# A change to a kernel

A Trainium2 kernel in Tile. Each change is traced through the code before it is run; then its result is given, and at the end why.

## The inputs

From the reference program:

~~~python
D_MODEL = 1024
BATCH = 1
SEQ = 512
DEPTH = 2
MLA_HEADS = 4
MLA_Q_LORA = 384
MLA_KV_LORA = 256
MLA_NOPE_DIM = 128
MLA_ROPE_DIM = 64
MLA_V_DIM = 128
MLA_WIDTH = MLA_HEADS * MLA_V_DIM
ROPE_THETA = 10000.0
Q_BLOCK = 128
MLSTM_HEADS = 4
MLSTM_HEAD_DIM = 64
MLSTM_WIDTH = MLSTM_HEADS * MLSTM_HEAD_DIM
MLSTM_CONV = 5
MLSTM_CHUNK = 64
FNET_GROUPS = 4
FNET_GROUP_DIM = 64
FNET_WIDTH = FNET_GROUPS * FNET_GROUP_DIM
MIX_WIDTH = MLA_WIDTH + MLSTM_WIDTH + FNET_WIDTH
IN_SPLITS = (MLA_Q_LORA, MLA_KV_LORA, MLA_ROPE_DIM, MLSTM_WIDTH, MLSTM_WIDTH, MLSTM_WIDTH, 4 * MLSTM_HEADS, FNET_WIDTH)
D_IN = MLA_Q_LORA + MLA_KV_LORA + MLA_ROPE_DIM + 3 * MLSTM_WIDTH + 4 * MLSTM_HEADS + FNET_WIDTH
D_FF = 2816
PLE_DIM = 256
EPS = 1e-6
kernel_name = 'hybrid_mla_mlstm_fnet_macaron_encoder'
~~~

The reference program's inputs, by name, type and shape:

~~~text
x: float32 [1, 512, 1024]
p: float32 [2, 1, 512, 256]
positions: int32 [1, 512]
ffn1_norm: float32 [2, 1024]
ffn1_w_gate: float32 [2, 1024, 2816]
ffn1_w_up: float32 [2, 1024, 2816]
ffn1_w_down: float32 [2, 2816, 1024]
mix_norm: float32 [2, 1024]
w_in: float32 [2, 1024, 1744]
mla_q_norm: float32 [2, 384]
mla_w_uq: float32 [2, 384, 768]
mla_kv_norm: float32 [2, 256]
mla_w_ukv: float32 [2, 256, 1024]
mlstm_conv_w: float32 [2, 5, 256]
mlstm_conv_b: float32 [2, 256]
mlstm_w_q: float32 [2, 4, 64, 64]
mlstm_w_k: float32 [2, 4, 64, 64]
mlstm_i_bias: float32 [2, 2, 4]
mlstm_f_bias: float32 [2, 2, 4]
mlstm_head_norm: float32 [2, 256]
mlstm_skip: float32 [2, 256]
fnet_w: float32 [2, 4, 64, 64]
fnet_b: float32 [2, 256]
w_out: float32 [2, 1024, 1024]
ffn2_norm: float32 [2, 1024]
ffn2_w_gate: float32 [2, 1024, 2816]
ffn2_w_up: float32 [2, 1024, 2816]
ffn2_w_down: float32 [2, 2816, 1024]
ple_gate_norm: float32 [2, 1024]
ple_w_gate: float32 [2, 1024, 1024]
ple_w_proj: float32 [2, 256, 1024]
ple_post_norm: float32 [2, 1024]
final_norm: float32 [1024]
~~~

## The kernel

This version passes the check below. Parts that the changes do not touch are left out, as marked.

~~~python
import math
from contextlib import ExitStack
import numpy as np
import concourse.bass as bass
import concourse.tile as tile
from concourse import mybir
from concourse._compat import with_exitstack
F32 = mybir.dt.float32
F32R = mybir.dt.float32r
I32 = mybir.dt.int32
AF = mybir.ActivationFunctionType
ALU = mybir.AluOpType
AX = mybir.AxisListType
P = 128
L = 2
D = 1024
T = 512
NT = T // P
NK = D // P
DFF = 2816
NF = DFF // P
QL = 384
KVL = 256
NH = 4
PLE = 256
EPS = 1e-6
HALF = T // 2
LEAD = 5
H = T // 2
PLAIN = 3
PLAIN0 = 4
GROUPS = (5, 4, 4, 4, 5)
NA = max(GROUPS) + 1
QD = 6
NB = HALF + 2
CHUNK = 8 * P
MLA_SCALE = (128 + 64) ** -0.5
_G = {}
# ... lines 39 to 43 left out
GW = _off
NG = L * GW + 8
C_ID = 0
C_ID2 = C_ID + P
C_DFT = C_ID2 + 64
C_INV = C_DFT + 2 * P
C_SGN = C_INV + 1
C_N = C_SGN + 1
TWO_PI = 2.0 * math.pi
# ... lines 53 to 55 left out
CH = {}
_n = 0
def _chunks(name, count):
    global _n
    CH[name] = _n
    _n += count
_chunks("f1gu", 2 * NF)
_chunks("f1d", NF)
_chunks("inN", 3)
_chunks("inT", 10)
# ... lines 66 to 73 left out
_chunks("proj", 2)
_chunks("gate", 8)
NCH = _n
@with_exitstack
def trunk(ctx: ExitStack, tc, xT, pT, pos, W, gains, cst, dftc, out):
    nc = tc.nc
    pools = lambda name, bufs, **kw: ctx.enter_context(tc.tile_pool(name=name, bufs=bufs, **kw))
# ... lines 81 to 83 left out
    wp = pools("wp", 3)
    sp = pools("sp", 2)
    ps = pools("ps", 4, space=bass.MemoryType.PSUM)
    def bank(tag="ps"):
        return ps.tile([P, T], F32, tag=tag, name=tag)
    mm = nc.tensor.matmul
    V, S, G = nc.vector, nc.scalar, nc.gpsimd
    gv = cp.tile([P, NG], F32, name="gv")
    nc.gpsimd.dma_start(gv, gains)
    cs = cp.tile([P, C_N], F32, name="cs")
    ident = cs[:, C_ID:C_ID + P]
    ones = cp.tile([P, 1], F32, name="ones")
    V.memset(ones, 1.0)
    ident2 = cp.tile([P, 64], F32R, name="ident2")
    def late_constants():
        S.copy(ident2, cs[:, C_ID2:C_ID2 + 64])
    def gcol(l, name, i=0):
        o, _ = _G[name]
        c = l * GW + o + i
        return gv[:, c:c + 1]
    def lo_of(lo, x, hi):
        V.tensor_tensor(lo, x, hi.bitcast(F32), op=ALU.subtract)
    def split(hi, lo, x):
        S.copy(hi, x)
        lo_of(lo, x, hi)
    ahead = {}
    def stream(l, c, width=CHUNK):
        if (l, c) in ahead:
            return ahead.pop((l, c))
        raw = wp.tile([P, width], F32, tag="wraw", name="wraw", bufs=2)
        nc.sync.dma_start(raw, W[l, c, :, 0:width])
        hi = wp.tile([P, width], F32R, tag="whi", name="whi")
        lo = wp.tile([P, width], F32R, tag="wlo", name="wlo")
        split(hi, lo, raw)
        return hi, lo
    def stream_pieces(l, c, n):
        raw = wp.tile([P, CHUNK], F32, tag="wraw", name="wraw", bufs=2)
        hi = wp.tile([P, CHUNK], F32R, tag="whi", name="whi")
        lo = wp.tile([P, CHUNK], F32R, tag="wlo", name="wlo")
        for i in range(n):
            b = slice(i * CHUNK // n, (i + 1) * CHUNK // n)
            nc.sync.dma_start(raw[:, b], W[l, c, :, b])
            split(hi[:, b], lo[:, b], raw[:, b])
            yield hi, lo
    def mm3(o, wh, wl, xh, xl, first, last):
        mm(o, wh, xh, start=first, stop=False)
        mm(o, wh, xl, start=False, stop=False)
        mm(o, wl, xh, start=False, stop=last)
    def rsqrt(y, v, n):
        s = sp.tile([P, n], I32, tag="rs_i", name="rs_i")
        V.tensor_single_scalar(s, v.bitcast(I32), 1, op=ALU.arith_shift_right)
        g = sp.tile([P, n], I32, tag="rs_g", name="rs_g")
        V.tensor_scalar(g, s, -1.0, 1597463007.0, op0=ALU.mult, op1=ALU.add)
        g = g.bitcast(F32)
        for i in range(3):
            a = sp.tile([P, n], F32, tag="rs_a", name="rs_a")
            V.scalar_tensor_tensor(a, g, -0.5, g, op0=ALU.mult, op1=ALU.mult)
            V.tensor_tensor(a, a, v, op=ALU.mult)
            t = y if i == 2 else sp.tile([P, n], F32, tag="rs_y", name="rs_y")
            V.scalar_tensor_tensor(t, a, 1.5, g, op0=ALU.add, op1=ALU.mult)
            g = t
    class Norm:
        def __init__(self, n):
            self.n, self.acc, self.sqs = n, None, []
        def square(self, x):
            if self.acc is None:
                self.acc = sp.tile([P, T], F32, tag="sqacc", name="sqacc")
                S.activation(self.acc, x, AF.Square)
                self.sqs.append(None)
            else:
                sq = sp.tile([P, T], F32, tag="sq", name="sq", bufs=1)
                S.activation(sq, x, AF.Square)
                self.sqs.append(sq)
        def sum(self):
            sq = self.sqs.pop(0)
            if sq is not None:
                V.tensor_tensor(self.acc, self.acc, sq, op=ALU.add)
        def add(self, x):
            self.square(x)
            self.sum()
        def tok(self, by=None, pt=None):
            pt = bank("pm") if pt is None else pt
            for c in range(NT):
                mm(pt[:, c:c + 1], self.acc[:, c * P:(c + 1) * P], ones, start=True, stop=True)
            var = sp.tile([P, NT], F32, tag="var", name="var")
            r = sp.tile([P, NT], F32, tag="rtok", name="rtok", bufs=4)
            if by is None:
                V.tensor_scalar(var, pt[:, 0:NT], 1.0 / self.n, EPS, op0=ALU.mult, op1=ALU.add)
            else:
                V.scalar_tensor_tensor(var, pt[:, 0:NT], 1.0 / self.n, by, op0=ALU.mult, op1=ALU.mult)
                V.tensor_tensor(var, var, by, op=ALU.mult)
                V.tensor_scalar(var, var, EPS, None, op0=ALU.add)
            rsqrt(r, var, NT)
            if by is not None:
                V.tensor_tensor(r, r, by, op=ALU.mult)
            return r
        def bc(self, r, scale=1.0, pb=None):
            pb = bank("pm") if pb is None else pb
            for c in range(NT):
                nc.tensor.transpose(pb[:, c * P:(c + 1) * P], r[:, c:c + 1].to_broadcast([P, P]), ident)
            rb = sp.tile([P, T], F32, tag="rbc", name="rbc", bufs=3)
            S.activation(rb, pb, AF.Copy, scale=scale)
            return rb
    cosT = cp.tile([P, T], F32, name="cosT")
    sinT = cp.tile([P, T], F32, name="sinT")
    def rope_tables():
        def tile(tag, dt=F32, bufs=None):
            return sp.tile([P, T], dt, tag=tag, name="rope", bufs=bufs)
# ... lines 192 to 207 left out
        for m, cc in ((k1, _c1), (k0, _c1), (k1, _c2), (k0, _c2), (k, _c3)):
            V.scalar_tensor_tensor(r, m, -cc, r, op0=ALU.mult, op1=ALU.add)
        V.tensor_scalar(r, r, math.pi, -math.pi, op0=ALU.min, op1=ALU.max)
        yield
        sn = tile("sq", bufs=1)
# ... lines 213 to 219 left out
    h = hp.tile([P, NK, T], F32, name="h")
    class Stage:
        def __init__(self, g):
            self.g, self.norm = g, Norm(D)
            self.hi, self.lo = [None] * NK, [None] * NK
        def chunk(self, m, norm=True):
            self.high(m, norm)
            self.low(m, norm)
        def high(self, m, norm=True):
            xh = xp.tile([P, T], F32R, tag="xh", name="xh", bufs=NK)
            S.activation(xh, h[:, m], AF.Copy, scale=self.g(m))
            self.hi[m] = xh
            if norm:
                self.norm.square(h[:, m])
        def low(self, m, norm=True):
            xl = xp.tile([P, T], F32R, tag="xl", name="xl", bufs=NK)
            V.scalar_tensor_tensor(xl, h[:, m], self.g(m), self.hi[m].bitcast(F32), op0=ALU.mult, op1=ALU.subtract)
            self.lo[m] = xl
            if norm:
                self.norm.sum()
        def tok(self):
            self.rt = self.norm.tok()
        def bc(self):
            self.rb = self.norm.bc(self.rt)
    def blocks(o, hi, lo, st, base=0, ks=range(NK)):
        for k in ks:
            b = slice((base + k) * P, (base + k + 1) * P)
            mm3(o, hi[:, b], lo[:, b], st.hi[k], st.lo[k], k == 0, k == NK - 1)
    def ffn(l, cgu, cd, st, nxt, first=False):
        with tc.tile_pool(name="ap", bufs=1) as ap, tc.manual_schedule():
            items, clock = [], [0.0]
            def item(us, run, tasks=()):
                items.append((clock[0], run, tasks))
                clock[0] += us
            def tile(tag, bufs, shape, dt=F32):
                return ap.tile([P] + shape, dt, tag=tag, name=tag, bufs=bufs)
            def qd(name="qd", dt=F32):
                return tile("qd", QD, [T], dt)
            def qa():
                return tile("qa", 4, [T])
            def pw():
                return tile("pw", 6, [2, T], F32R)
            LAST = NF - GROUPS[-1]
            acts = {}
            def act(f):
                if f not in acts:
                    acts[f] = tile("ah", NA, [T], F32R), tile("al", NA, [T], F32R)
                return acts[f]
            class Chunk:
                def __init__(self, c):
                    self.c, self.raw, self.hi, self.lo = c, None, None, None
                    if (l, c) in ahead:
                        self.hi, self.lo = ahead.pop((l, c))
                def load(self):
                    if self.raw is None and self.hi is None:
                        self.raw = wp.tile([P, CHUNK], F32, tag="wraw", name="wraw", bufs=2)
                        nc.sync.dma_start(self.raw, W[l, self.c])
                def high(self, n=1):
                    if self.hi is None:
                        self.load()
                        self.hi = wp.tile([P, CHUNK], F32R, tag="whi", name="whi")
                        for i in range(n):
                            b = slice(i * CHUNK // n, (i + 1) * CHUNK // n)
                            S.copy(self.hi[:, b], self.raw[:, b])
                def low(self):
                    if self.lo is None:
                        self.high()
                        self.lo = wp.tile([P, CHUNK], F32R, tag="wlo", name="wlo")
                        lo_of(self.lo, self.raw, self.hi)
                def tasks(self, n=1, lead=12.0):
                    def prep():
                        self.high(n)
                        self.low()
                    return [(lead + 6.0, self.load), (lead, prep)]
            np0 = PLAIN0 if first else PLAIN
            Th, Tl = [], []
            xgs, ts, side = {}, {}, []
            def step():
                for x in list(side):
                    if next(x, None) is None:
                        side.remove(x)
            def gated(f):
                ps2 = pairs[f]
                t = qa()
                V.tensor_tensor(t, ps2[0], st.rb, op=ALU.mult)
                S.activation(t, t, AF.Silu)
                yield True
                V.tensor_tensor(t, ps2[1], t, op=ALU.mult)
                ah, al = act(f)
                S.copy(ah, t)
                yield True
                lo_of(al, t, ah)
            def quarters(i):
                xg = xgs[i] = tile("pw", 6, [2, T])
                for j in range(2):
                    S.activation(xg[:, j], h[:, i + 4 * j], AF.Copy, scale=st.g(i + 4 * j))
                t = ts[i] = tile("pw", 6, [4, H])
                b11, b12, b22 = xg[:, 0, 0:H], xg[:, 0, H:T], xg[:, 1, H:T]
                G.tensor_tensor(t[:, 0], b11, b12, op=ALU.subtract)
                G.tensor_tensor(t[:, 1], b22, b12, op=ALU.subtract)
            def combined(i):
                xg, t = xgs.pop(i), ts[i]
                V.scalar_tensor_tensor(t[:, 2], t[:, 0], -1.0, xg[:, 1, H:T], op0=ALU.mult, op1=ALU.subtract)
                V.scalar_tensor_tensor(t[:, 3], t[:, 2], -1.0, xg[:, 1, 0:H], op0=ALU.mult, op1=ALU.subtract)
            def combined_high(i):
                Th.append(tile("th", 4, [4, H], F32R))
                S.copy(Th[i], ts[i])
            def combined_low(i):
                Tl.append(tile("tl", 4, [4, H], F32R))
                lo_of(Tl[i], ts.pop(i), Th[i])
            def gate(f):
                side.append(gated(f))
                next(side[-1])
            pairs = []
            chunks = [Chunk(cgu + n) for n in range(2 * np0)]
            norm_bank = []
            def tok():
                norm_bank.append(bank("pm"))
                st.rt = st.norm.tok(pt=norm_bank[0])
            def bc():
                st.rb = st.norm.bc(st.rt, pb=norm_bank[0])
            def plain(n, ks=range(NK)):
                if n % 2 == 0 and 0 in ks:
                    pairs.append((bank("ps"), bank("pm")))
                blocks(pairs[n // 2][n % 2], chunks[n].hi, chunks[n].lo, st, ks=ks)
            def beside(n):
                if n + 2 < 2 * np0:
                    chunks[n + 2].high()
                if n + 1 < 2 * np0:
                    chunks[n + 1].low()
            def opening(n):
                def run():
# ... lines 352 to 356 left out
                    if 0 <= i - 1 < 4:
                        combined(i - 1)
                        combined_high(i - 1)
                    step()
                    for f in {5: (0, 1), 6: (2,), 7: (3,)}.get(n, ()):
                        gate(f)
                    if 0 <= i - 1 < 4:
                        combined_low(i - 1)
# ... lines 365 to 374 left out
                chunks[2].low()
                quarters(0)
                quarters(1)
                for i in range(2):
                    combined(i)
                    combined_high(i)
                for i in range(2):
                    combined_low(i)
                tok()
                chunks[3].high()
            def later(n):
                def run():
                    plain(n)
                    beside(n)
                    if n == 2:
                        quarters(2)
                        quarters(3)
                    if n in (2, 3):
                        combined(n)
                        combined_high(n)
                    step()
                    if n > 2:
                        gate(n - 3)
                    if n in (2, 3):
                        combined_low(n)
                    if n == 2:
                        bc()
                return run
            loads = lambda n: [(18.0, chunks[n].load)]
            if first:
                for n in range(2 * np0):
                    item(5.6, opening(n), loads(n))
            else:
                def prepare():
                    for n in range(2):
                        chunks[n].high()
                        chunks[n].low()
                item(11.2, opening2, [(19.0, lambda: (chunks[0].load(), chunks[1].load())), (18.0, prepare)])
                for n in range(2, 2 * np0):
                    item(5.6, later(n), loads(n))
            U = {}
            def parts(u, src):
                p = U[u]["w", src] = pw()
                S.copy(p[:, 0], U[u][src])
                lo_of(p[:, 1], U[u][src], p[:, 0])
            def load(u, name, half, add=None):
                up = W[l, cgu + 2 * u + 1]
                gate = W[l, cgu + 2 * u]
                def dma():
                    U[u][name] = qd()
                    nc.sync.dma_start(U[u][name], up[:, half * T:(half + 1) * T])
                def acc():
                    nc.gpsimd.dma_start(U[u][name], up[:, T:2 * T] if add == "A22" else gate[:, 0:T],
                                        accum_op=ALU.add)
                return [(24.0, dma), (17.0, acc)] if add else [(17.0, dma)]
            def sums(u):
                d = U[u]
                raw = d["gate"].raw
                d["S2"] = qa()
                V.tensor_tensor(d["S2"], raw[:, 0:T], d["S1"], op=ALU.add)
                d["S4"] = qa()
                V.tensor_tensor(d["S4"], raw[:, T:2 * T], d["S2"], op=ALU.add)
            def right(name):
                if name in ("B11", "B21", "B22"):
                    k0, c = {"B11": (0, 0), "B21": (4, 0), "B22": (4, H)}[name]
                    return [(st.hi[k0 + i][:, c:c + H], st.lo[k0 + i][:, c:c + H]) for i in range(4)]
                j = ("T1", "T3", "T2", "T4").index(name)
                return [(Th[i][:, j], Tl[i][:, j]) for i in range(4)]
            def product(u, o, wh, wl, name, first):
                for i, (bh, bl) in enumerate(right(name)):
                    b = slice(i * P, (i + 1) * P)
                    for j, (x, y) in enumerate(((wh, bh), (wh, bl), (wl, bh))):
                        mm(U[u][o], x[:, b], y, start=first and i + j == 0, stop=i == 3 and j == 2,
                           skip_group_check=not first)
            def small(tag):
                return tile(tag, 2, [H])
            h1, h2 = slice(0, H), slice(H, T)
            def finish(u):
                d = U[u]
                S.activation(d["g2"], d["g2"], AF.Silu)
                G.tensor_tensor(d["g2"], d["g2"], d["c22"], op=ALU.mult)
            def finish2(u):
                d = U.pop(u)
                ah, al = act(u)
                split(ah[:, h2], al[:, h2], d["g2"])
            def p1(u):
                U[u] = {"gate": Chunk(cgu + 2 * u)}
                def run():
                    d = U[u]
                    d["B"] = bank("ps")[:, 0:H]
                    hi, lo = d["gate"].hi, d["gate"].lo
                    product(u, "B", hi[:, 0:T], lo[:, 0:T], "B11", True)
                    d["g1"] = small("g1")
                    S.copy(d["g1"], d["B"])
                    step()
                return run, U[u]["gate"].tasks(2, 10.1)
            def p5(u):
                def run():
                    d = U[u]
                    d["E"] = bank("ps")[:, 0:H]
                    p = d["w", "S1"]
                    product(u, "E", p[:, 0], p[:, 1], "T1", True)
                    step()
                def prep():
                    parts(u, "S1")
                    sums(u)
                return run, load(u, "S1", 0, "A22") + [(7.0, prep)]
            def p2(u, after=None):
                def run():
                    d = U[u]
                    d["A"] = bank("pm")[:, 0:H]
                    hi, lo = d["gate"].hi, d["gate"].lo
                    product(u, "A", hi[:, T:2 * T], lo[:, T:2 * T], "B21", True)
                    V.tensor_tensor(d["g1"], d["g1"], d["A"], op=ALU.add)
                    G.tensor_tensor(d["g1"], d["g1"], st.rb[:, h1], op=ALU.mult)
                    step()
                    if after is not None:
                        finish2(after)
                return run, []
            def p6(u):
                def run():
                    d = U[u]
                    p = d["w", "S2"]
                    product(u, "B", p[:, 0], p[:, 1], "T2", False)
                    d["g2"] = small("g2")
                    S.copy(d["g2"], d["B"])
                return run, [(7.0, lambda: parts(u, "S2"))]
            def p7(u, after=None):
                def run():
                    d = U[u]
                    p = d["w", "S3"]
                    product(u, "B", p[:, 0], p[:, 1], "T3", False)
                    d["c22"] = small("c22")
                    S.copy(d["c22"], d["B"])
# ... lines 509 to 516 left out
            def p4(u):
                def run():
                    d = U[u]
                    p = d["w", "A22"]
                    product(u, "B", p[:, 0], p[:, 1], "T4", False)
                    V.scalar_tensor_tensor(d["g1"], d["B"], -1.0, d["g1"], op0=ALU.mult, op1=ALU.mult)
                    ah, al = act(u)
                    split(ah[:, h1], al[:, h1], d["g1"])
                return run, load(u, "A22", 1) + [(7.0, lambda: parts(u, "A22"))]
            def p3(u):
                def run():
                    d = U[u]
                    p = d["w", "S4"]
                    product(u, "E", p[:, 0], p[:, 1], "B22", False)
                    V.tensor_tensor(d["g2"], d["g2"], d["E"], op=ALU.add)
                    G.tensor_tensor(d["g2"], d["g2"], st.rb[:, h2], op=ALU.mult)
                return run, [(7.0, lambda: parts(u, "S4"))]
            pys = {}
            def flush(m, last):
                y = pys.pop(m)
                if not last:
                    py, y = y, qa()
                    V.tensor_tensor(y, py, st.rb, op=ALU.mult)
                V.scalar_tensor_tensor(h[:, m], y, 0.5, h[:, m], op0=ALU.mult, op1=ALU.add)
                if last:
                    nxt.high(m)
                    if m:
                        nxt.low(m - 1)
                    if m == NK - 1:
                        nxt.low(m)
            def down(f0, nf, pieces, last):
                ws = {}
                for m, a, b in pieces:
                    tasks, new = [], []
                    for j in range((m * nf + a) // 8, (m * nf + b - 1) // 8 + 1):
                        if j not in ws:
                            ws[j] = Chunk(cd + f0 + j)
                            tasks += ws[j].tasks(lead=8.0)
                    def run(m=m, a=a, b=b):
                        if a == 0:
                            pys[m] = bank("pm" if m % 2 or last and m < 4 else "ps")
                        for i in range(a, b):
                            w = ws[(m * nf + i) // 8]
                            c = slice((m * nf + i) % 8 * P, ((m * nf + i) % 8 + 1) * P)
                            mm3(pys[m], w.hi[:, c], w.lo[:, c], *acts[f0 + i], i == 0, i == nf - 1)
                        if b == nf:
                            flush(m, last)
                    yield 0.7 * (b - a), run, tasks
            def put(us, rt):
                item(us, *rt)
            SL = 1.434
# ... lines 568 to 571 left out
            for u in range(np0, NF - 1):
# ... lines 573 to 580 left out
                if u == f0 + GROUPS[g]:
                    rope = rope_tables() if first and g == 0 else None
                    for m, x in enumerate(down(f0, GROUPS[g], [(m, 0, GROUPS[g]) for m in range(NK)], False)):
                        item(*x)
                        if rope and m in (0, 4, 6):
                            if m == 0:
                                item(0.0, late_constants)
# ... lines 588 to 606 left out
            for t0, run, _ in items:
                while tasks and tasks[0][0] <= t0:
                    tasks.pop(0)[2]()
                run()
    def mix(l, st, nxt):
        with tc.tile_pool(name="mp", bufs=1) as mp, tc.manual_schedule(engines={mybir.EngineType.PE}):
            SLOTS = {"t2": 5, "tm": 3, "w1": 6, "sx": 4, "cx": 4, "m": 8, "hs": 2, "lat": 10}
            def t2(name, tag="t2", dt=F32):
                return mp.tile([P, T], dt, tag=tag, name=name, bufs=SLOTS[tag])
            def pair(name, tag):
                return t2(name + "h", tag, F32R), t2(name + "l", tag, F32R)
            def xpair():
                return (xp.tile([P, T], F32R, tag="xh", name="xh", bufs=NK),
                        xp.tile([P, T], F32R, tag="xl", name="xl", bufs=NK))
            def inT(i, tag="ps"):
                wh, wl = stream(l, CH["inT"] + i)
                pt = bank(tag)
                blocks(pt, wh, wl, st)
                return pt
            ys = [None] * NK
            def tokens(first, n, width, after=()):
                per = -(-NK // n)
                pns = [bank() for _ in range(NT)]
                for k in range(NK):
                    if k % per == 0:
                        wh, wl = stream(l, first + k // per, width * min(per, NK - k))
                    b = slice((k % per) * width, (k % per + 1) * width)
                    for c in range(NT):
                        ts = slice(c * P, (c + 1) * P)
                        xh, xl, pn = st.hi[k][:, ts], st.lo[k][:, ts], pns[c][:, 0:width]
                        mm(pn, xh, wh[:, b], start=k == 0, stop=False)
                        mm(pn, xh, wl[:, b], start=False, stop=False)
                        mm(pn, xl, wh[:, b], start=False, stop=k == NK - 1)
                    if k in after:
                        after[k]()
                return pns
            va = mp.tile([P, NT, NH, 65], F32, name="va")
            V.memset(va[:, :, :, 64:65], 1.0)
            g16 = mp.tile([P, NT, 16], F32, name="g16")
            o = l * GW + _G["ifb"][0]
            pns = tokens(CH["inN"], 3, 272)
            st.tok()
            pmx = [inT(0, "pm")]
# ... lines 650 to 657 left out
            na = mp.tile([P, NT, 8], F32, name="na")
            V.scalar_tensor_tensor(na, f8, -1.0, f8, op0=ALU.mult, op1=ALU.min)
            S.activation(na, na, AF.Exp)
            S.activation(na, na, AF.Ln, bias=1.0)
            gp = mp.tile([P, NT, 2, 2, 32], F32, name="gp")
# ... lines 663 to 667 left out
            def row(name):
                return t2(name, "w1")[0:64]
# ... lines 670 to 685 left out
            mprev = mp.tile([64, NT], F32, name="mprev")
# ... lines 687 to 691 left out
            blm = mp.tile([64, NT], F32, name="blm")
            V.tensor_tensor(blm[0:32], b3[0:32, :, P - 1], m3[0:32, :, P - 1], op=ALU.subtract)
            V.tensor_tensor(blm[32:64], b3[32:64, :, 0], m3[32:64, :, 0], op=ALU.subtract)
            dec = mp.tile([64, NT], F32, name="dec")
            V.tensor_tensor(dec, blm, mprev, op=ALU.add)
            S.activation(dec, dec, AF.Exp)
            rhl = mp.tile([P, T], F32R, name="rhl")
# ... lines 699 to 707 left out
            def latent_in(pt, nm, fs, tag):
                f = t2("lat", tag)
                S.copy(f, pt)
                nm.add(pt)
                fs.append(f)
            def latent_out(fs, rb, gname):
                out = []
                for j, f in enumerate(fs):
                    V.scalar_tensor_tensor(f, f, gcol(l, gname, j), rb, op0=ALU.mult, op1=ALU.mult)
                    out.append(pair("lat", "lat"))
                    split(*out[j], f)
                return out
            def halves_swapped(src):
                rot = t2("rot")
                for q in range(4):
                    nc.scalar.dma_start(rot[32 * q:32 * q + 32], src[32 * (q ^ 1):32 * (q ^ 1) + 32])
                return rot
            def rope(src, rot):
                V.tensor_tensor(src, src, cosT, op=ALU.mult)
                V.tensor_tensor(rot, rot, sinT, op=ALU.mult)
                V.tensor_tensor(src, src, rot, op=ALU.add)
# ... lines 729 to 733 left out
            for n, z in ((1, qa), (2, qb)):
# ... lines 735 to 739 left out
                for a in range(n):
                    dst = mp.tile([P, NT, 2, 4], F32, name="col%d%d" % (n, a))
# ... lines 742 to 747 left out
            colN = mp.tile([P, NT, 2, 4], F32, name="colN")
# ... lines 749 to 755 left out
            decN = mp.tile([P, 4, NT], F32, name="decN")
# ... lines 757 to 818 left out
            warm = sp.tile([P, 1], F32, tag="mxs", name="warm", bufs=4)
            S.activation(warm, xc[1][:, 0:1], AF.Exp, scale=0.0)
            def gate_out(j):
                pt = inT(2 + j)
                s = t2("sg", "sx")
                V.tensor_tensor(s, pt, st.rb, op=ALU.mult)
                sg.append(s)
            Cst = [mp.tile([P, NT, 2, 65], F32, name="cst%d" % j) for j in range(2)]
            blk = mp.tile([P, 6, 2, 65], F32, name="blk")
            tis = mp.tile([P, 6, 2, 65], F32, name="tis")
# ... lines 829 to 861 left out
            def similar(hd):
                j, e = hd // 2, hd % 2
                er = slice(64 * e, 64 * e + 64)
                pS = pSs[hd] = bank("pm")
                for c in range(NT):
                    ts = slice(c * P, (c + 1) * P)
                    mm(pS[:, ts], kT[j][er, ts], qT[j][er, ts], start=True, stop=True)
            def decay(hd, d):
                pr = bank("ps")
                mm(pr, ident2[:, 32 * d + hd:32 * d + hd + 1].to_broadcast([P, P]), rhl, start=True, stop=True)
                E = t2("E", "tm")
# ... lines 873 to 881 left out
            def outputs(hd, d):
                j, e = hd // 2, hd % 2
                if d == 0:
                    hNs[hd] = mp.tile([P, 2, NT, 65], F32, tag="hN", name="hN", bufs=2)
# ... lines 886 to 897 left out
                den = sp.tile([P, 2, NT], F32, tag="den", name="den")
# ... lines 899 to 908 left out
            def spectral_weights():
                dh, dl = [], []
                for i in range(2):
                    raw = wp.tile([P, NT * NB], F32, tag="wraw", name="wraw", bufs=2)
                    nc.sync.dma_start(raw, dftc[i])
                    a = wp.tile([P, NT * NB], F32R, tag="whi", name="whi")
                    b = wp.tile([P, NT * NB], F32R, tag="wlo", name="wlo")
# ... lines 916 to 928 left out
            def over_time(j, i):
                pu = bank()
                for c in range(NT):
                    b = slice(c * NB, (c + 1) * NB)
                    zb = slice((c % 2) * 256 + j * P, (c % 2) * 256 + (j + 1) * P)
                    zh, zl = zs[c // 2]
                    mm3(pu[:, 0:NB], zh[:, zb], zl[:, zb], dh[i][:, b], dl[i][:, b], c == 0, c == NT - 1)
                uh, ul = pair("u", "t2" if i + j == 2 else "cx")
                split(uh[:, 0:NB], ul[:, 0:NB], pu[:, 0:NB])
                us[j, i] = uh, ul
            def over_features(j, i):
                mb = slice((2 * j + i) * P, (2 * j + i + 1) * P)
                uh, ul = us[j, i]
                pe = E2[j, i] = bank()
                mm3(pe[:, 0:NB], mhl[0][:, mb], mhl[1][:, mb], uh[:, 0:NB], ul[:, 0:NB], True, True)
            def mirrored(j):
                even, odd = E2[j, 0], E2[j, 1]
                os = t2("os")
                S.copy(os[:, 0:NB], odd[:, 0:NB])
                y = t2("yf")
                fb = gcol(l, "fb", j)
                V.scalar_tensor_tensor(y[:, 0:HALF + 1], even[:, 0:HALF + 1], fb, os[:, 0:HALF + 1],
                                       op0=ALU.add, op1=ALU.subtract)
                V.scalar_tensor_tensor(y[:, T - 1:HALF:-1], even[:, 1:HALF], fb, os[:, 1:HALF],
                                       op0=ALU.add, op1=ALU.add)
                ys[6 + j] = pair("y", "cx")
                split(*ys[6 + j], y)
            def head_norm():
                ssq = sp.tile([P, 4 * NT], F32, tag="ssq", name="ssq")
# ... lines 958 to 963 left out
                rr = sp.tile([P, 4 * NT], F32, tag="rr", name="rr")
# ... lines 965 to 969 left out
            def gated_out(j):
                pt = bank("pm")
                for c in range(NT):
                    nc.tensor.transpose(pt[:, c * P:(c + 1) * P], hs[j][:, c * P:(c + 1) * P], ident)
                y = t2("ym", "tm")
                V.scalar_tensor_tensor(y, pt, gcol(l, "hn", j), xc[j], op0=ALU.mult, op1=ALU.add)
                V.tensor_tensor(y, y, sg[j], op=ALU.mult)
                ys[4 + j] = pair("y", "sx")
                split(*ys[4 + j], y)
            def up(wh, wl, base, src):
                pt = bank()
                for j in range(len(src)):
                    b = slice((base + j) * P, (base + j + 1) * P)
                    mm3(pt, wh[:, b], wl[:, b], src[j][0], src[j][1], j == 0, j == len(src) - 1)
                return pt
            kqs, qr, vs, probs, turned, pys = [], [], [], {}, {}, {}
            def ups(hd, w=None):
                wh, wl = w or stream(l, CH["ukq"] + hd, 640)
                k, q = xpair(), xpair()
                split(*k, up(wh, wl, 0, ck))
                split(*q, up(wh, wl, 2, cq))
                kqs.append((k, q))
            def rotary(i):
                wh, wl = stream(l, CH["uqr"] + i, 384)
                pt = up(wh, wl, 0, cq)
                f = t2("f")
                S.copy(f, pt)
                return f, halves_swapped(f)
            def rotated(f, rot):
                rope(f, rot)
                for e in range(2):
                    q = t2("qr", "w1", F32R)
                    src = f[64 * e:64 * e + 64]
                    S.copy(q[0:64], src)
                    lo_of(q[64:128], src, q[0:64])
                    qr.append(q)
            def value(c):
                pt = bank()
                ts = slice(c * P, (c + 1) * P)
                for j in range(2):
                    b = slice(j * T, (j + 1) * T)
                    mm3(pt, ck[j][0][:, ts], ck[j][1][:, ts], vw[0][:, b], vw[1][:, b], j == 0, j == 1)
                v = xpair()
                split(*v, pt)
                vs.append(v)
            def score(hd, c):
                (kh, kl), (qh, ql) = kqs[hd]
                ts = slice(c * P, (c + 1) * P)
                pS = bank("pm")
                mm3(pS, qh[:, ts], ql[:, ts], kh, kl, True, False)
                mm(pS, qr[hd][:, ts], krh, start=False, stop=False)
                mm(pS, qr[hd][:, ts], krl, start=False, stop=True)
                mx = sp.tile([P, 1], F32, tag="mxs", name="mxs", bufs=4)
                V.tensor_reduce(mx, pS, axis=AX.X, op=ALU.max, negate=True)
                pr = t2("prob", "m")
                sm = sp.tile([P, 1], F32, tag="sms", name="sms", bufs=4)
# ... lines 1026 to 1032 left out
            def turn(hd, kt):
                pt = bank()
                for c in range(NT):
                    nc.tensor.transpose(pt[:, c * P:(c + 1) * P], probs[hd, c][:, kt * P:(kt + 1) * P], ident)
                turned[hd, kt] = pair("p", "t2")
                split(*turned[hd, kt], pt)
            def apply(hd, kt):
                if kt == 0:
                    pys[hd] = bank()
                b = slice(hd * P, (hd + 1) * P)
                mm3(pys[hd], vs[kt][0][:, b], vs[kt][1][:, b], *turned[hd, kt], kt == 0, kt == NT - 1)
                if kt == NT - 1:
                    ys[hd] = pair("y", ("hs", "tm", "lat", "lat")[hd])
                    split(*ys[hd], pys[hd])
            def output(m, ks, po=None):
                if po is None:
                    po = bank("pm" if m % 2 else "ps")
                    wos[m] = stream(l, CH["out"] + m)
                wh, wl = wos[m]
                for k in ks:
                    b = slice(k * P, (k + 1) * P)
                    mm3(po, wh[:, b], wl[:, b], ys[k][0], ys[k][1], k == 6, k == 3)
                if k == 3:
                    V.tensor_tensor(h[:, m], h[:, m], po, op=ALU.add)
                    nxt.chunk(m)
                return po
            wos = {}
# ... lines 1060 to 1084 left out
            mirrored(1)
            vw = stream(l, CH["ukvv"])
            value(0)
            outputs(1, 0)
# ... lines 1089 to 1109 left out
            rots.append(rotary(1))
            wk1 = stream(l, CH["ukq"] + 1, 640)
            for x in pairs[0:LEAD - 1]:
                score(*x)
# ... lines 1114 to 1116 left out
            for i, (hd, c) in enumerate(pairs):
# ... lines 1118 to 1128 left out
                if i in (1, 5):
                    ups(2 + i // 4)
                if hd == 3 and c in (0, 2):
                    po = output(0, (6, 7, 4, 5) if c == 0 else (0, 1, 2), po)
            apply(*pairs[-1])
# ... lines 1134 to 1138 left out
    def ple(l, st, nxt):
        with tc.tile_pool(name="pp", bufs=2) as pp, tc.manual_schedule(engines={mybir.EngineType.PE}):
            raw = wp.tile([P, 2 * T], F32, tag="wraw", name="wraw", bufs=2)
            nc.sync.dma_start(raw, pT[l])
            ph = wp.tile([P, 2 * T], F32R, tag="whi", name="whi")
            pl = wp.tile([P, 2 * T], F32R, tag="wlo", name="wlo")
# ... lines 1145 to 1148 left out
            for m in range(NK):
                if m % 4 == 0:
                    wj = stream(l, CH["proj"] + m // 4)
                pe = bank("pm" if m % 2 else "ps")
                for j in range(2):
                    b = slice((2 * (m % 4) + j) * P, (2 * (m % 4) + j + 1) * P)
                    mm3(pe, wj[0][:, b], wj[1][:, b], ph[:, j * T:(j + 1) * T], pl[:, j * T:(j + 1) * T], j == 0, j == 1)
                e = pp.tile([P, T], F32, tag="e", name="e", bufs=NK)
# ... lines 1157 to 1159 left out
            def gate(i, pg, ts):
                t = pp.tile([P, T], F32, tag="t", name="t")[:, ts]
                V.tensor_tensor(t, pg, st.rb[:, ts], op=ALU.mult)
                S.activation(t, t, AF.Sigmoid)
                V.tensor_tensor(t, t, es[i][:, ts], op=ALU.mult)
                V.tensor_tensor(h[:, i, ts], h[:, i, ts], t, op=ALU.add)
            def post(r, pb=None):
                rb = nm.bc(r, pb=pb)
                for i in range(NK):
                    V.scalar_tensor_tensor(es[i], es[i], gcol(l, "post", i), rb, op0=ALU.mult, op1=ALU.mult)
            if nxt is not None:
                pgs = []
                for m in range(NK):
                    gh, gl = stream(l, CH["gate"] + m)
                    pgs.append(bank("pm" if m % 2 else "ps"))
                    blocks(pgs[m], gh, gl, st)
# ... lines 1176 to 1178 left out
                    if m == 1:
                        st.bc()
                        post(r)
                    for i in ((), (), (0, 1, 2), (m,))[min(m, 3)]:
                        gate(i, pgs[i], slice(0, T))
                        nxt(i)
                return
            def fg(m):
                return gv[:, L * GW + m:L * GW + m + 1]
# ... lines 1188 to 1190 left out
            def final_tok(b):
                pt = bank("pm")
                for c in range(NT // 2):
                    cs2 = slice(c * P, (c + 1) * P)
                    mm(pt[:, c:c + 1], accs[b][:, cs2], ones, start=True, stop=False)
                    for i, sq in enumerate(sqs[b]):
                        mm(pt[:, c:c + 1], sq[:, cs2], ones, start=False, stop=i == 1)
                var = sp.tile([P, NT], F32, tag="var", name="var")[:, 0:NT // 2]
                V.tensor_scalar(var, pt[:, 0:NT // 2], 1.0 / D, EPS, op0=ALU.mult, op1=ALU.add)
                r = sp.tile([P, NT], F32, tag="rtok", name="rtok", bufs=4)
                rsqrt(r[:, 0:NT // 2], var, NT // 2)
                rs.append(r)
            def final_out(b):
                pb = bank("pm")
                for c in range(NT // 2):
                    nc.tensor.transpose(pb[:, c * P:(c + 1) * P], rs[b][:, c:c + 1].to_broadcast([P, P]), ident)
                pb = pb[:, 0:T // 2]
                for i, (m, n) in enumerate(((0, 4), (4, 7), (7, 8))):
                    x = h[:, m:n, half[b]]
                    if n < NK:
                        V.tensor_tensor(x, x, pb.unsqueeze(1).to_broadcast([P, n - m, T // 2]), op=ALU.mult)
                    else:
                        V.scalar_tensor_tensor(x[:, 0], x[:, 0], fg(m), pb, op0=ALU.mult, op1=ALU.mult)
                    (nc.scalar if i % 2 else nc.sync).dma_start(out[:, m:n, half[b]], x)
            for b in range(2):
                pgs = []
                acc = pp.tile([P, T // 2], F32, tag="acc", name="acc")
                accs.append(acc)
                for m in range(NK):
                    if b == 0:
                        raw = pp.tile([P, CHUNK], F32, tag="gr", name="gr", bufs=3)
                        nc.sync.dma_start(raw, W[l, CH["gate"] + m])
                        gw.append((pp.tile([P, CHUNK], F32R, tag="gh", name="gh", bufs=NK),
                                   pp.tile([P, CHUNK], F32R, tag="gl", name="gl", bufs=NK)))
                        split(*gw[m], raw)
                    pgs.append(bank("pm" if m % 2 else "ps")[:, 0:T // 2])
                    for k in range(NK):
                        kb = slice(k * P, (k + 1) * P)
                        mm3(pgs[m], gw[m][0][:, kb], gw[m][1][:, kb], st.hi[k][:, half[b]], st.lo[k][:, half[b]],
                            k == 0, k == NK - 1)
                    if b == 0 and m in (0, 2):
                        norm_banks.append(bank("pm"))
                    if b == 0 and m == 0:
                        st.rt = st.norm.tok(pt=norm_banks[0])
                    if b == 0 and m == 2:
                        st.rb = st.norm.bc(st.rt, pb=norm_banks[0])
                        r = nm.tok(pt=norm_banks[1])
                    if b == 0 and m == 3:
                        post(r, norm_banks[1])
                    if b == 1 and m == 2:
                        final_tok(0)
                    if b == 1 and m == 4:
                        final_out(0)
                    for i in ((), (), (), (0, 1, 2, 3), (m,))[min(m, 4)] if b == 0 else (m,):
                        gate(i, pgs[i], half[b])
                        sq = acc if i == 0 else pp.tile([P, T // 2], F32, tag="sq", name="sq")
                        S.activation(sq, h[:, i, half[b]], AF.Square)
                        if i < NK - 1:
                            S.activation(h[:, i, half[b]], h[:, i, half[b]], AF.Copy, scale=fg(i))
                        if i >= NK - 2:
                            sqs[b].append(sq)
                        elif i:
                            V.tensor_tensor(acc, acc, sq, op=ALU.add)
            final_tok(1)
            final_out(1)
    def stage(l, name):
        return Stage(lambda m: gcol(l, name, m))
    st = stage(0, "ffn1")
    c = CH["f1gu"]
    pieces = stream_pieces(0, c, 4)
    for m in range(NK):
        nc.scalar.dma_start(h[:, m], xT[:, m])
        st.chunk(m, norm=False)
        if m < 4:
            ahead[0, c] = next(pieces)
        if m in (3, 5):
            ahead[0, c + m // 2] = stream(0, c + m // 2)
    nc.scalar.dma_start(cs, cst)
    for m in range(NK):
        st.norm.add(h[:, m])
    for l in range(L):
        s_mix, s_f2, s_pl = stage(l, "mix"), stage(l, "ffn2"), stage(l, "pleg")
        ffn(l, CH["f1gu"], CH["f1d"], st, s_mix, l == 0)
        mix(l, s_mix, s_f2)
        ffn(l, CH["f2gu"], CH["f2d"], s_f2, s_pl)
        st = stage(l + 1, "ffn1") if l + 1 < L else None
        ple(l, s_pl, st and st.chunk)
def _lhs(w):
    k, m = w.shape
    return w.reshape(k // P, P, m // P, P).transpose(2, 1, 0, 3).reshape(m // P, P, k)
def _rhs(w):
    k, n = w.shape
    return w.reshape(k // P, P, n).transpose(1, 0, 2).reshape(P, -1)
def _cols(v):
    return v.reshape(-1, P).T
def _pack(a):
    W = np.zeros((L, NCH, P, CHUNK), np.float32)
    gains = np.zeros((P, NG), np.float32)
    for l in range(L):
        def put(name, i, blk):
            W[l, CH[name] + i, :, :blk.shape[1]] = blk
        for n in ("1", "2"):
            g, u = _lhs(a[f"ffn{n}_w_gate"][l]), _lhs(a[f"ffn{n}_w_up"][l])
            for f in range(NF):
                put(f"f{n}gu", 2 * f, g[f])
                put(f"f{n}gu", 2 * f + 1, u[f])
            d = _lhs(a[f"ffn{n}_w_down"][l]).reshape(NK, P, NF, P).transpose(1, 0, 2, 3)
            f0 = 0
            for nf in GROUPS:
# ... lines 1300 to 1310 left out
        tiles = _lhs(np.concatenate([mx, mo, ckv, kr, kr, cq], 1))
# ... lines 1312 to 1326 left out
        for i, n in enumerate(("mlstm_w_q", "mlstm_w_k", "fnet_w")):
            for hd in range(NH):
                e = 64 * (hd % 2)
                c = (2 * i + hd // 2) * P + e
                W[l, CH["small"], e:e + 64, c:c + 64] = a[n][l][hd]
        t = _lhs(a["w_out"][l])
        for m in range(NK):
# ... lines 1334 to 1338 left out
        for m in range(NK):
            put("gate", m, t[m])
        for n, v in (("ffn1", a["ffn1_norm"][l]), ("mix", a["mix_norm"][l]), ("ffn2", a["ffn2_norm"][l]),
                     ("pleg", a["ple_gate_norm"][l]), ("post", a["ple_post_norm"][l]), ("qn", a["mla_q_norm"][l]),
# ... lines 1343 to 1352 left out
def _constants():
    cst = np.zeros((P, C_N), np.float64)
    cst[:, C_ID:C_ID + P] = np.eye(P)
    cst[:, C_ID2:C_ID2 + 64] = np.tile(np.eye(64), (2, 1))
# ... lines 1357 to 1369 left out
def kernel(**inputs):
# ... lines 1371 to 1382 left out
    }
    nc = _bacc.Bacc("TRN2", target_bir_lowering=False, num_devices=1)
    args = [nc.dram_tensor(f"in_{n}", v.shape, mybir.dt.from_np(v.dtype), kind="ExternalInput").ap()
            for n, v in arrays.items()]
    args.append(nc.dram_tensor("out_0", (P, NK, T), F32, kind="ExternalOutput").ap())
# ... lines 1388 to 1393 left out
~~~

## The check

Each version is built for the chip and then run in the instruction-level simulator with its race detector on. The run must end, and the outputs must be finite and agree with the reference within bounds. A version can fail by a data race, a semaphore race, a deadlock, NaN or inf, wrong values, a read of memory that it has not written, or a refusal by the build. The simulator fills memory that was never written with NaN and refuses most reads of bytes that still belong to an earlier tile. Tile gives a tile its slot at its first write; tiles of one tag take their slots in the order in which the code first writes them, while other ready work may be reordered; a deadlock over slots is found when the kernel is built. The race detector takes semaphore waits and drains, with what follows from them, as order. Queue order serves between TensorE's matmuls and transposes, except in the row-tile case below; on another engine it does not order a compute instruction's write after an earlier compute instruction's read, whatever the distance. It also counts as data races, when nothing orders them, two engines on one PSUM bank and 32-partition quadrant, reads included; two matmuls from different row tiles of one tiling mode into one bank and quadrant; and two Pool instructions in which different Q7 cores both read or both write the same 16 partitions, the cores being counted from each operand's start partition. A wait on an engine's compute instruction covers its earlier compute instructions. Most reads of SBUF or PSUM bytes last written under another tensor's name are refused, padding included.

## Change 1, to the kernel above

~~~diff
--- before.py
+++ after.py
@@ -245,7 +245,7 @@
         for k in ks:
             b = slice((base + k) * P, (base + k + 1) * P)
             mm3(o, hi[:, b], lo[:, b], st.hi[k], st.lo[k], k == 0, k == NK - 1)
-    def ffn(l, cgu, cd, st, nxt, first=False):
+    def ffn(l, cgu, cd, st, nxt, first=False, late=False):
         with tc.tile_pool(name="ap", bufs=1) as ap, tc.manual_schedule():
             items, clock = [], [0.0]
             def item(us, run, tasks=()):
@@ -393,11 +393,14 @@
                         combined(n)
                         combined_high(n)
                     step()
-                    if n > 2:
-                        gate(n - 3)
+                    if late and n == 5:
+                        step()
+                    for f in (range(n - 3, n - 2), {4: (0, 1), 5: (2,)}.get(n, ()))[late]:
+                        if f >= 0:
+                            gate(f)
                     if n in (2, 3):
                         combined_low(n)
-                    if n == 2:
+                    if n == 2 + late:
                         bc()
                 return run
             loads = lambda n: [(18.0, chunks[n].load)]
@@ -1228,20 +1231,20 @@
                         kb = slice(k * P, (k + 1) * P)
                         mm3(pgs[m], gw[m][0][:, kb], gw[m][1][:, kb], st.hi[k][:, half[b]], st.lo[k][:, half[b]],
                             k == 0, k == NK - 1)
-                    if b == 0 and m in (0, 2):
+                    if b == 0 and m in (0, 3):
                         norm_banks.append(bank("pm"))
                     if b == 0 and m == 0:
                         st.rt = st.norm.tok(pt=norm_banks[0])
-                    if b == 0 and m == 2:
+                    if b == 0 and m == 3:
                         st.rb = st.norm.bc(st.rt, pb=norm_banks[0])
                         r = nm.tok(pt=norm_banks[1])
-                    if b == 0 and m == 3:
+                    if b == 0 and m == 5:
                         post(r, norm_banks[1])
-                    if b == 1 and m == 2:
+                    if b == 1 and m == 4:
                         final_tok(0)
-                    if b == 1 and m == 4:
+                    if b == 1 and m == 6:
                         final_out(0)
-                    for i in ((), (), (), (0, 1, 2, 3), (m,))[min(m, 4)] if b == 0 else (m,):
+                    for i in (range(6) if m == 5 else range(max(6, m), m + 1)) if b == 0 else (m,):
                         gate(i, pgs[i], half[b])
                         sq = acc if i == 0 else pp.tile([P, T // 2], F32, tag="sq", name="sq")
                         S.activation(sq, h[:, i, half[b]], AF.Square)
@@ -1270,7 +1273,7 @@
         st.norm.add(h[:, m])
     for l in range(L):
         s_mix, s_f2, s_pl = stage(l, "mix"), stage(l, "ffn2"), stage(l, "pleg")
-        ffn(l, CH["f1gu"], CH["f1d"], st, s_mix, l == 0)
+        ffn(l, CH["f1gu"], CH["f1d"], st, s_mix, l == 0, l > 0)
         mix(l, s_mix, s_f2)
         ffn(l, CH["f2gu"], CH["f2d"], s_f2, s_pl)
         st = stage(l + 1, "ffn1") if l + 1 < L else None
~~~

### Trace

1. The diff, in order.
 - `ffn` gains `late=False`.
 - `later(n)`: a second `step()` at n = 5 when late. Gates come from an indexed tuple: 0 and 1 at n = 4, 2 at n = 5. `bc()` moves to n == 2 + late. Touched: tags "qa", "ah", "al", "rbc", and the PSUM tags "ps" and "pm".
 - Final `ple`, b = 0: second norm bank at m = 3, `bc` and `nm.tok` at m = 3, `post` at m = 5.
 - Final `ple`, b = 1: `final_tok(0)` at m = 4, `final_out(0)` at m = 6.
 - Final `ple` gate list: gates 0..5 at m = 5, then m. Tags "pm", "ps", "sq", "t".
 - The call passes `l > 0` as late to the first FFN of each layer.

2. Which calls change. Layer 0 ffn1 has first=True and uses `opening`, with late False. Both ffn2 calls keep late False. There `(range(n - 3, n - 2), ...)[False]` gives f = -1 at n = 2, dropped by `if f >= 0`, and then 0, 1, 2 at n = 3, 4, 5. `bc()` stays at n == 2. Those calls are identical to before, so only layer 1 ffn1 changes.

3. Layer 1 ffn1 by hand, np0 = 3. n = 2: plain(2), `step()` with an empty `side`, no gate, no bc. n = 3: plain(3), no gate, then `bc()`. n = 4: plain(4), gate(0), gate(1). n = 5: plain(5), two steps, gate(2). Is `st.rb` set before it is used? Its first user is `V.tensor_tensor(t, ps2[0], st.rb, ...)` at n = 4, and bc ended n = 3. Nothing printed at n = 2 or 3 reads it. `opening2` is partly left out; its printed end calls `tok()`, which sets `norm_bank[0]` and `st.rt`.

4. The generators. At n = 5 the first `step()` runs stage two of f = 0 and f = 1: `V.tensor_tensor(t, ps2[1], t)` and `S.copy(ah, t)`. The second runs `lo_of(al, t, ah)`, after which `next(x, None)` gives None and both are removed; iteration is over `list(side)`, so removal is safe. pairs[0][1] was filled by plain(1) and pairs[1][1] by plain(3). gate(2) reads pairs[2][0], filled by plain(4). Its second stage falls to the `step()` in p1 and its third to p5, just as in the old schedule. All three activations are therefore still written, in the order 0, 1, 2, within NA = 6 slots.

5. Could "qa" (4 slots) lock up, since this region is in program order? t0 and t1 are taken at n = 4. At n = 5 both are last read by `lo_of` before gate(2) takes t2. If `sums(3)` ran before n = 5, S2 and S4 would bring the count to 4, and the double step would then free two before t2. With p5 after p1, the prep task falls near 28.03 and runs before the item at 33.6, where only t2 is live. The placing loop is partly left out, but either placement fits, and the old order held t1 and t2 at that point.

6. PSUM in that FFN: "pm" and "ps" have four slots each. Writes on pm: pairs[0][1], norm bank, pairs[1][1], pairs[2][1], four at most. Holding the norm bank until the end of n = 3 still leaves the fourth slot for plain(5). On ps: three pair banks, then `d["B"]` takes the fourth. `d["E"]` takes the bank freed by gate(0) at n = 4. `d["A"]` on pm finds the norm bank freed by the copy into `rb`. No request depends on a later release.

7. Between tok and the later bc, can `st.rt` be overwritten? Tag "rtok" has 4 slots and no other norm runs in this window; Tile also holds a slot until its last reader. The bank is read by VectorE for `var` and then written by transposes. The Trainium skill on PSUM wants same-bank accesses of two engines ordered; Tile tracks that dependence through the one tile.

8. Final `ple`, b = 0. Gate list: for m ≤ 4, `range(max(6, m), m + 1)` is range(6, ≤5), empty. m = 5 gives 0..5, m = 6 gives 6, m = 7 gives 7. Each gate runs once, after rb (m = 3) and post (m = 5).
 ps: m = 0, 2, 4, 6 use four slots with no reuse.
 pm: norm0, pgs[1], pgs[3], norm1, which is four. pgs[5] needs a fifth. norm0's last access is the ScalarE copy in `bc` at m = 3, whose transposes precede pgs[5] on TensorE, so the slot comes free. The transposes of `post` go into norm1, still held. pgs[7] takes a slot freed by gate(1) or by bank norm1, both before it in program order.

9. Does the new list index `pgs` too early? gate(5) at m = 5 comes after `pgs.append` and the matmuls of m = 5. `norm_banks[1]` is appended at m = 3 and used at m = 3 and 5. `r` is set at m = 3 and read at m = 5. No name is read before it is bound.

10. b = 1 and tag "sq", two slots. `sqs[0]` holds the squares of i = 6 and 7 until `final_tok(0)`, now at m = 4. The square for m = 1 in half 1 needs one of those slots, so it waits for TensorE to reach `final_tok(0)`. Does TensorE wait on that square? Before it come the matmuls of m = 1..4, whose operands are st.hi, st.lo and gw, all ready. Their banks: ps for 0, 2, 4 reuse banks drained by half 0 gates; pm for 1 and 3 likewise, and the final_tok bank is a third. `final_tok(0)` reads `accs[0]`, `sqs[0]` and `ones`; "acc" has two slots, so half 1's acc does not displace it. There is no cycle, even if ScalarE were to stand at the blocked square. The old code had this wait too, with m = 2 as its target; the new one is longer but is met.

11. After m = 4: pgs[5] is the fourth pm bank. `final_out(0)` at m = 6 takes a fifth, for which pgs[1] is released by the first VectorE op of gate(1). That op writes "t", not "sq", and the squares are unblocked by then anyway. pgs[7], `final_tok(1)` and `final_out(1)` follow with gates and drained readers behind them. `rs[0]` exists from m = 4, before m = 6. `final_out(0)` touches only half 0 of h, whose scaling was issued in b = 0, i = 7 included, since `final_out` scales that with `fg(7)`.

12. Values: the arithmetic of norm, gates and outputs is unchanged; only positions move. No tile grows, so no space sum is needed. No new engine and operand pairing appears.

13. Weighing: the riskiest new access is the square of half 1, m = 1, into the "sq" slot still held for `final_tok(0)`. It is closed by `final_tok(0)` depending only on `accs[0]`, `sqs[0]` and TensorE work that needs no later gate. Next is gate(2)'s `qa()`, closed by the added `step()`. Left-out lines of `opening2` and of the placing loop leave a small remainder. The forecast is a pass.

Verdict before the run: it passes the check (chance of passing: 90 in 100).

### Result

The version passed the check. It also gave the right result on a Trainium2 chip.

## Why change 1 passed

A near version deadlocked:

~~~text
DeadlockException: Deadlock detected!
Tile wraw_11021 (needed by I-11022, InstDMACopy from kernel.py::276) is waiting for a slot of tag 'wraw' (without tag= or offset=, a tile's tag is its name) of pool 'wp' (bufs=2); all of that tag's slots are held by wraw_10917, wraw_10956.
Tile qa_11009 (needed by I-11010, InstTensorTensor from kernel.py::437) is waiting for a slot of tag 'qa' (without tag= or offset=, a tile's tag is its name) of pool 'ap' (bufs=4); all of that tag's slots are held by qa_10950, qa_10953, qa_11001, qa_11007.
If the tiles on a line above must be live at the same time, raise bufs= for their tag or give some of them another tag.
[cut]
~~~

From that version to this one:

~~~diff
--- before.py
+++ after.py
@@ -394,4 +394,6 @@
                         combined_high(n)
                     step()
+                    if late and n == 5:
+                        step()
                     for f in (range(n - 3, n - 2), {4: (0, 1), 5: (2,)}.get(n, ()))[late]:
                         if f >= 0:
~~~

The tight place is tag "qa", four slots, in layer 1's first FFN. With late true, `{4: (0, 1), 5: (2,)}` takes two tiles at n = 4. Each lives until `lo_of(al, t, ah)`, the generator's third stage.

At n = 5 the first `step()` runs only the second stage of both. The added `step()` runs both `lo_of` and frees both tiles before `gate(2)` takes one. `sums` then takes S2 and S4: three live.

Without it t0, t1, t2 and S2 fill the tag and S4 is a fifth. The message fits: `qa_11009`, wanted by an InstTensorTensor, waits on `qa_10950`, `qa_10953`, `qa_11001` and `qa_11007`. Likely these are t0, t1, t2 and S2; the message gives no roles. The next `step()` stands in p1, behind `sums` in the manual order, so the release comes too late. The blocked `sums` also reads the gate chunk's `raw`, which likely is one of the two `wraw` tiles that `wraw_11021` waits for.

The kernel before the change staggered the gates: t1, t2, S2 and S4, exactly four.

The deciding rule, a tile waits while all slots of its tag are held, comes from the message. The near version's deadlock was found at build, so it says nothing of a chip; this version ran correctly on one.

The trace in hindsight. The forecast was right. Step 5 decided it: it counted t2 live before `sums` and credited the double step with freeing two tiles. It treated the placement as open; the message, with three gate tiles likely held beside S2, supports `sums` running after n = 5. Step 13 ranked the "sq" wait above this one; the run shows the "qa" slots were the nearer danger.

Step 11 is false in "i = 7 included": `if i < NK - 1` scales only i = 0 to 6 in the loop, and `final_out` scales 7 with `fg(m)`. The conclusion about half 0 stands.

Steps 3, 4 and 5 rested partly on left-out lines of `opening2` and of the loop that places p1 and p5; the pass settles those doubts for this version.

To carry over. When gates in a manually ordered FFN are bunched, count the tiles of their tag that are live at the next taker, here `sums`, and check which generators have had their last `step()` before it: the others still hold a slot, as t2 does here, and with the taker's own tiles they must fit within the tag's slots.
